# Four probability buffers instead of two for the later attention query blocks, with new waits in the bias step

A Trainium2 kernel in raw Bass, reviewed for correctness before it was run.

## The reference

~~~python
import math
import jax, jax.numpy as jnp
from jax import lax
import numpy as np
D_MODEL = 1024
BATCH = 1
SEQ = 512
DEPTH = 1
DEC_BATCH = 8
DEC_SEQ = 8
PAST_LEN = 2048
PAGE_SIZE = 128
ATT_WIDTH = D_MODEL // 2
SSM_WIDTH = D_MODEL - ATT_WIDTH
HEAD_DIM = 64
N_HEADS = ATT_WIDTH // HEAD_DIM
BRANCHES = ((128, 1), (512, 4), (2048, 16))
MAX_WINDOW = 2048
BLK = 128
SSM_GROUP = 16
N_SSM_GROUPS = SSM_WIDTH // SSM_GROUP
SSM_STATE = 64
DT_MIN = 0.001
DT_MAX = 0.1
PEER_HEADS = 8
N_KEYS = 128
N_EXPERTS = N_KEYS * N_KEYS
PEER_TOPK = 16
D_KEY = 256
PEER_BLOCK = 128
PLE_DIM = 256
ALPHA = (2 * DEPTH) ** 0.25
BETA = (8 * DEPTH) ** -0.25
LN_EPS = 1e-5
kernel_name = "hybrid_s5_dilated_peer_decoder_step"
def _alibi_slopes():
    return 2.0 ** (-8.0 * jnp.arange(1, N_HEADS + 1, dtype=jnp.float32) / N_HEADS)
def _layer_norm(x, g, b):
    xf = x.astype(jnp.float32)
    mu = jnp.mean(xf, -1, keepdims=True)
    var = jnp.mean(jnp.square(xf - mu), -1, keepdims=True)
    return ((xf - mu) * lax.rsqrt(var + LN_EPS)).astype(x.dtype) * g + b
def _rms_norm(x, g):
    xf = x.astype(jnp.float32)
    return (xf * lax.rsqrt(jnp.mean(xf * xf, -1, keepdims=True) + LN_EPS)).astype(x.dtype) * g
def _in_proj(x, w_in, b_in):
    B, T, _ = x.shape
    proj = x @ w_in + b_in
    q, k, v, u = jnp.split(proj, [ATT_WIDTH, 2 * ATT_WIDTH, 3 * ATT_WIDTH], axis=-1)
    heads = lambda t: t.reshape(B, T, N_HEADS, HEAD_DIM)
    return heads(q), heads(k), heads(v), u.reshape(B, T, N_SSM_GROUPS, SSM_GROUP)
def _dilated_branch_prompt(q, k, v, window, dilation, slopes):
    B, S, H, E = q.shape
    L = S // dilation
    steps = window // dilation
    nb = -(-L // BLK)
    Lp = nb * BLK
    def to_sub(t):
        t = t.reshape(B, L, dilation, H, E).transpose(0, 2, 1, 3, 4)
        t = jnp.pad(t, ((0, 0), (0, 0), (0, Lp - L), (0, 0), (0, 0)))
        return t.reshape(B, dilation, nb, BLK, H, E)
    def with_prev(t):
        prev = jnp.pad(t[:, :, :-1], ((0, 0), (0, 0), (1, 0), (0, 0), (0, 0), (0, 0)))
        return jnp.concatenate([prev, t], axis=3)
    qs = to_sub(q)
    kk = with_prev(to_sub(k))
    vv = with_prev(to_sub(v))
    s = jnp.einsum('bdnqhe,bdnkhe->bdnhqk', qs, kk).astype(jnp.float32) * (E ** -0.5)
    qi = jnp.arange(BLK)[:, None]
    kj = jnp.arange(2 * BLK)[None, :]
    delta = qi - kj + BLK
    jglob = jnp.arange(nb)[:, None, None] * BLK - BLK + kj[None]
    valid = (delta >= 0) & (delta <= steps) & (jglob >= 0)
    bias = -slopes[:, None, None] * (dilation * delta).astype(jnp.float32)
    s = jnp.where(valid[None, None, :, None], s + bias[None, None, None], -jnp.inf)
    lse = jax.nn.logsumexp(s, axis=-1)
    p = jnp.exp(s - lse[..., None])
    o = jnp.einsum('bdnhqk,bdnkhe->bdnqhe', p.astype(vv.dtype), vv)
    o = o.reshape(B, dilation, Lp, H, E)[:, :, :L].transpose(0, 2, 1, 3, 4).reshape(B, S, H, E)
    lse = lse.transpose(0, 1, 2, 4, 3).reshape(B, dilation, Lp, H)[:, :, :L]
    lse = lse.transpose(0, 2, 1, 3).reshape(B, S, H)
    return o, lse
def _dilated_branch_sample(q, kc, vc, window, dilation, slopes):
    B, T, H, E = q.shape
    W = kc.shape[1] - T
    steps = window // dilation
    m = jnp.arange(steps + 1)
    rows = W + jnp.arange(T)[:, None] - dilation * m[None, :]
    valid = rows >= 0
    rows = jnp.maximum(rows, 0)
    kg = jnp.take(kc, rows, axis=1)
    vg = jnp.take(vc, rows, axis=1)
    s = jnp.einsum('bthe,btmhe->bhtm', q, kg).astype(jnp.float32) * (E ** -0.5)
    bias = -slopes[:, None, None] * (dilation * m).astype(jnp.float32)[None, None, :]
    s = jnp.where(valid[None, None], s + bias, -jnp.inf)
    lse = jax.nn.logsumexp(s, axis=-1)
    p = jnp.exp(s - lse[..., None])
    o = jnp.einsum('bhtm,btmhe->bthe', p.astype(vg.dtype), vg)
    return o, lse.transpose(0, 2, 1)
def _merge_branches(outs, lses):
    w = jax.nn.softmax(jnp.stack(lses, 0), axis=0)
    return jnp.einsum('rbth,rbthe->bthe', w.astype(outs[0].dtype), jnp.stack(outs, 0))
def _attn_prompt(q, k, v):
    slopes = _alibi_slopes()
    outs, lses = [], []
    for window, dilation in BRANCHES:
        o, l = _dilated_branch_prompt(q, k, v, window, dilation, slopes)
        outs.append(o)
        lses.append(l)
    return _merge_branches(outs, lses)
def _attn_sample(q, kc, vc):
    slopes = _alibi_slopes()
    outs, lses = [], []
    for window, dilation in BRANCHES:
        o, l = _dilated_branch_sample(q, kc, vc, window, dilation, slopes)
        outs.append(o)
        lses.append(l)
    return _merge_branches(outs, lses)
def _ssm(u, h0_re, h0_im, lam_re, lam_im, log_dt, b_re, b_im, c_re, c_im, d_skip):
    f32 = jnp.float32
    dt = jnp.exp(log_dt.astype(f32))[:, None]
    lr, li = lam_re.astype(f32), lam_im.astype(f32)
    mag = jnp.exp(lr * dt)
    a_re = mag * jnp.cos(li * dt)
    a_im = mag * jnp.sin(li * dt)
    den = lr * lr + li * li
    nr = a_re - 1.0
    z_re = (nr * lr + a_im * li) / den
    z_im = (a_im * lr - nr * li) / den
    uf = u.astype(f32)
    bu_re = jnp.einsum('btgp,gnp->btgn', uf, b_re.astype(f32))
    bu_im = jnp.einsum('btgp,gnp->btgn', uf, b_im.astype(f32))
    x_re = z_re * bu_re - z_im * bu_im
    x_im = z_re * bu_im + z_im * bu_re
    h0r, h0i = h0_re.astype(f32), h0_im.astype(f32)
    x_re = x_re.at[:, 0].add(a_re * h0r - a_im * h0i)
    x_im = x_im.at[:, 0].add(a_re * h0i + a_im * h0r)
    def combine(e1, e2):
        a1r, a1i, b1r, b1i = e1
        a2r, a2i, b2r, b2i = e2
        return (a2r * a1r - a2i * a1i, a2r * a1i + a2i * a1r,
                a2r * b1r - a2i * b1i + b2r, a2r * b1i + a2i * b1r + b2i)
    elems = (jnp.broadcast_to(a_re, x_re.shape), jnp.broadcast_to(a_im, x_re.shape), x_re, x_im)
    _, _, h_re, h_im = lax.associative_scan(combine, elems, axis=1)
    y = (jnp.einsum('btgn,gpn->btgp', h_re, c_re.astype(f32))
         - jnp.einsum('btgn,gpn->btgp', h_im, c_im.astype(f32))
         + d_skip.astype(f32) * uf)
    return y, h_re[:, -1], h_im[:, -1]
def _peer(h, w_pq, sub_keys1, sub_keys2, peer_u, peer_v):
    B, T, D = h.shape
    x = h.reshape(B * T, D)
    n = x.shape[0]
    nblk = -(-n // PEER_BLOCK)
    x = jnp.pad(x, ((0, nblk * PEER_BLOCK - n), (0, 0))).reshape(nblk, PEER_BLOCK, D)
    def block(xb):
        q = (xb @ w_pq).reshape(PEER_BLOCK, PEER_HEADS, 2, D_KEY // 2)
        s1 = jnp.einsum('thk,nk->thn', q[:, :, 0], sub_keys1).astype(jnp.float32)
        s2 = jnp.einsum('thk,nk->thn', q[:, :, 1], sub_keys2).astype(jnp.float32)
        v1, i1 = lax.top_k(s1, PEER_TOPK)
        v2, i2 = lax.top_k(s2, PEER_TOPK)
        cand = (v1[..., :, None] + v2[..., None, :]).reshape(PEER_BLOCK, PEER_HEADS, PEER_TOPK * PEER_TOPK)
        sc, ci = lax.top_k(cand, PEER_TOPK)
        e = (jnp.take_along_axis(i1, ci // PEER_TOPK, -1) * N_KEYS
             + jnp.take_along_axis(i2, ci % PEER_TOPK, -1))
        g = jax.nn.softmax(sc, axis=-1)
        u = peer_u[e]
        v = peer_v[e]
        a = jax.nn.gelu(jnp.einsum('td,thkd->thk', xb, u).astype(jnp.float32))
        return jnp.einsum('thk,thkd->td', (g * a).astype(v.dtype), v)
    out = lax.map(block, x)
    return out.reshape(-1, D)[:n].reshape(B, T, D)
def _layer_tail(x, att, ssm_y, p, w_glu, b_glu, g_att_out, g_ssm_out, w_out, b_out,
                ln1_g, ln1_b, w_pq, sub_keys1, sub_keys2, peer_u, peer_v,
                w_ple, w_ple_gate, ln2_g, ln2_b):
    B, T, _ = x.shape
    z = jax.nn.gelu(ssm_y.reshape(B, T, SSM_WIDTH)).astype(x.dtype)
    ssm_out = z * jax.nn.sigmoid(z @ w_glu + b_glu)
    mixed = jnp.concatenate([_rms_norm(att.reshape(B, T, ATT_WIDTH), g_att_out),
                             _rms_norm(ssm_out, g_ssm_out)], axis=-1)
    h = _layer_norm(ALPHA * x + mixed @ w_out + b_out, ln1_g, ln1_b)
    ple = jax.nn.sigmoid(h @ w_ple_gate) * (p @ w_ple)
    ffn = _peer(h, w_pq, sub_keys1, sub_keys2, peer_u, peer_v)
    return _layer_norm(ALPHA * h + ffn + ple, ln2_g, ln2_b)
def setup_inputs(seed: int = 0) -> dict:
    key = jax.random.key(seed)
    ks = jax.random.split(key, 36)
    f32 = jnp.float32
    nrm = lambda i, shape, scale=1.0: scale * jax.random.normal(ks[i], shape, f32)
    w_buf = min(MAX_WINDOW, PAST_LEN)
    L = DEPTH
    col_scale = jnp.concatenate([jnp.ones((2 * ATT_WIDTH,), f32), jnp.full((ATT_WIDTH,), BETA, f32),
                                 jnp.ones((SSM_WIDTH,), f32)])
    return {
        "x_prompt": nrm(0, (BATCH, SEQ, D_MODEL)),
        "x_sample": nrm(1, (DEC_BATCH, DEC_SEQ, D_MODEL)),
        "cache_k": nrm(2, (L, DEC_BATCH, w_buf, N_HEADS, HEAD_DIM)),
        "cache_v": nrm(3, (L, DEC_BATCH, w_buf, N_HEADS, HEAD_DIM), BETA),
        "state_ssm_re": nrm(4, (L, DEC_BATCH, N_SSM_GROUPS, SSM_STATE), 0.5),
        "state_ssm_im": nrm(5, (L, DEC_BATCH, N_SSM_GROUPS, SSM_STATE), 0.5),
        "p_prompt": nrm(6, (L, BATCH, SEQ, PLE_DIM)),
        "p_sample": nrm(7, (L, DEC_BATCH, DEC_SEQ, PLE_DIM)),
        "w_in": nrm(8, (L, D_MODEL, 3 * ATT_WIDTH + SSM_WIDTH), D_MODEL ** -0.5) * col_scale,
        "b_in": nrm(9, (L, 3 * ATT_WIDTH + SSM_WIDTH), 0.02),
        "lam_re": -0.5 + nrm(10, (L, N_SSM_GROUPS, SSM_STATE), 0.01),
        "lam_im": jnp.pi * jnp.arange(SSM_STATE, dtype=f32) + nrm(11, (L, N_SSM_GROUPS, SSM_STATE), 0.01),
        "log_dt": jax.random.uniform(ks[12], (L, N_SSM_GROUPS), f32, math.log(DT_MIN), math.log(DT_MAX)),
        "ssm_b_re": nrm(13, (L, N_SSM_GROUPS, SSM_STATE, SSM_GROUP), (2 * SSM_GROUP) ** -0.5),
        "ssm_b_im": nrm(14, (L, N_SSM_GROUPS, SSM_STATE, SSM_GROUP), (2 * SSM_GROUP) ** -0.5),
        "ssm_c_re": nrm(15, (L, N_SSM_GROUPS, SSM_GROUP, SSM_STATE), (2 * SSM_STATE) ** -0.5),
        "ssm_c_im": nrm(16, (L, N_SSM_GROUPS, SSM_GROUP, SSM_STATE), (2 * SSM_STATE) ** -0.5),
        "ssm_d": nrm(17, (L, N_SSM_GROUPS, SSM_GROUP)),
        "w_glu": nrm(18, (L, SSM_WIDTH, SSM_WIDTH), SSM_WIDTH ** -0.5),
        "b_glu": nrm(19, (L, SSM_WIDTH), 0.02),
        "g_att_out": 1.0 + nrm(20, (L, ATT_WIDTH), 0.02),
        "g_ssm_out": 1.0 + nrm(21, (L, SSM_WIDTH), 0.02),
        "w_out": nrm(22, (L, D_MODEL, D_MODEL), BETA * D_MODEL ** -0.5),
        "b_out": nrm(23, (L, D_MODEL), 0.02),
        "ln1_g": 1.0 + nrm(24, (L, D_MODEL), 0.02),
        "ln1_b": nrm(25, (L, D_MODEL), 0.02),
        "w_pq": nrm(26, (L, D_MODEL, PEER_HEADS * D_KEY), D_MODEL ** -0.5),
        "sub_keys1": nrm(27, (L, N_KEYS, D_KEY // 2), (D_KEY // 2) ** -0.5),
        "sub_keys2": nrm(28, (L, N_KEYS, D_KEY // 2), (D_KEY // 2) ** -0.5),
        "peer_u": nrm(29, (L, N_EXPERTS, D_MODEL), D_MODEL ** -0.5),
        "peer_v": nrm(30, (L, N_EXPERTS, D_MODEL), BETA),
        "w_ple": nrm(31, (L, PLE_DIM, D_MODEL), PLE_DIM ** -0.5),
        "w_ple_gate": nrm(32, (L, D_MODEL, D_MODEL), D_MODEL ** -0.5),
        "ln2_g": 1.0 + nrm(33, (L, D_MODEL), 0.02),
        "ln2_b": nrm(34, (L, D_MODEL), 0.02),
    }
def reference(x_prompt, x_sample, cache_k, cache_v, state_ssm_re, state_ssm_im, p_prompt, p_sample,
              w_in, b_in, lam_re, lam_im, log_dt, ssm_b_re, ssm_b_im, ssm_c_re, ssm_c_im, ssm_d,
              w_glu, b_glu, g_att_out, g_ssm_out, w_out, b_out, ln1_g, ln1_b,
              w_pq, sub_keys1, sub_keys2, peer_u, peer_v, w_ple, w_ple_gate, ln2_g, ln2_b):
    yp, ys = x_prompt, x_sample
    w_keep = min(MAX_WINDOW, x_prompt.shape[1])
    kp_l, vp_l, srp_l, sip_l, ks_l, vs_l, srs_l, sis_l = [], [], [], [], [], [], [], []
    for i in range(DEPTH):
        ssm_params = (lam_re[i], lam_im[i], log_dt[i], ssm_b_re[i], ssm_b_im[i],
                      ssm_c_re[i], ssm_c_im[i], ssm_d[i])
        tail_params = (w_glu[i], b_glu[i], g_att_out[i], g_ssm_out[i], w_out[i], b_out[i],
                       ln1_g[i], ln1_b[i], w_pq[i], sub_keys1[i], sub_keys2[i], peer_u[i], peer_v[i],
                       w_ple[i], w_ple_gate[i], ln2_g[i], ln2_b[i])
        q, k, v, u = _in_proj(yp, w_in[i], b_in[i])
        att = _attn_prompt(q, k, v)
        h0 = jnp.zeros((yp.shape[0], N_SSM_GROUPS, SSM_STATE), jnp.float32)
        sy, hr, hi = _ssm(u, h0, h0, *ssm_params)
        kp_l.append(k[:, -w_keep:])
        vp_l.append(v[:, -w_keep:])
        srp_l.append(hr)
        sip_l.append(hi)
        yp = _layer_tail(yp, att, sy, p_prompt[i], *tail_params)
        q, k, v, u = _in_proj(ys, w_in[i], b_in[i])
        kc = jnp.concatenate([cache_k[i].astype(k.dtype), k], axis=1)
        vc = jnp.concatenate([cache_v[i].astype(v.dtype), v], axis=1)
        att = _attn_sample(q, kc, vc)
        sy, hr, hi = _ssm(u, state_ssm_re[i], state_ssm_im[i], *ssm_params)
        ks_l.append(k)
        vs_l.append(v)
        srs_l.append(hr)
        sis_l.append(hi)
        ys = _layer_tail(ys, att, sy, p_sample[i], *tail_params)
    return (yp, ys, jnp.stack(kp_l), jnp.stack(vp_l), jnp.stack(srp_l), jnp.stack(sip_l),
            jnp.stack(ks_l), jnp.stack(vs_l), jnp.stack(srs_l), jnp.stack(sis_l))
_drawn_inputs = setup_inputs
def setup_inputs(seed=0):
    import zlib
    import numpy as np
    out = dict(_drawn_inputs(seed))
    spreads = {}
    factors = {'lam_re': 4.061,
     'b_glu': 4.82,
     'g_att_out': 2.884,
     'g_ssm_out': 2.812,
     'ln2_g': 2.831,
     'ln2_b': 2.852}
    for name, (base, spread) in spreads.items():
        noise = np.random.default_rng([zlib.crc32(name.encode()), seed]).standard_normal(out[name].shape)
        drawn = base * np.exp(spread * noise) if base else spread * noise
        out[name] = __import__('jax').numpy.asarray(drawn.astype(out[name].dtype))
    for name, factor in factors.items():
        out[name] = (out[name] * factor).astype(out[name].dtype)
    return out
~~~

## The kernel before

This version passed the check below.

Parts that the change does not touch are left out, as marked.

~~~python
from contextlib import ExitStack
import numpy as np
import concourse.bass as bass
from concourse import mybir
F32 = mybir.dt.float32
U32 = mybir.dt.uint32
ALU = mybir.AluOpType
ACT = mybir.ActivationFunctionType
AX = mybir.AxisListType
P = 128
D = 1024
DC = D // P
AW = 512
CT = AW // P
NH, HD = 8, 64
SEQ, NB, NT = 512, 8, 8
ST = NB * NT
TOK = SEQ + ST
QB = SEQ // P
BLOCKS = QB + 1
PAST = 2048
BRANCHES = ((128, 1), (512, 4), (2048, 16))
NG, GC, NS = 32, 16, 64
SJ = NG * NS // P
COLD = (PAST - 512) // 2
NK = COLD + 512
KT = NK // P
SK = NK + ST
PLE = 256
PH, PK = 8, 16
EXP = PH * PK
NKEY = 128
ALPHA = 2.0 ** 0.25
EPS = 1e-5
RING = 8
HALF = RING // 2
PAIR = 2
TG = 32
SG = P // TG
STEPS = QB * EXP + EXP // 2
TWO_PI = 2.0 * np.pi
TP_HI = 6.28125
TP_LO = TWO_PI - TP_HI
FIRST_BANKS = 1024
WIDE = [2 * P, 2 * P + ST]
ROUND = 1.5 * 2.0 ** 23
NEG = -3.0e38
# ... lines 48 to 84 left out
PART_SLOT = [0, 1, 3, 2]
PIECES = ([("u", c, x) for x in range(2) for c in range(CT)] + [(kind, c, 0) for kind in "qk" for c in range(CT)]
          + [("v", 0, 0)] + [(kind, c, 1) for kind in "qk" for c in range(CT)] + [("v", b, 0) for b in range(1, BLOCKS)])
FIRST_V = 4 * CT
LAST_V = len(PIECES) - 1
ATT_STEP = 5
POOL_FROM = 9
UNITS = [(qb, h) for qb in range(QB) for h in range(NH)]
def order_of_front():
# ... lines 94 to 98 left out
    for n in range(steps + 1):
        k = n - ATT_STEP
        now = [2 * k, 2 * k + 1] if 0 <= k < NH // 2 else []
        was = [2 * k - 2, 2 * k - 1] if 1 <= k <= NH // 2 else []
        p = pieces.get(n, [])
        following = [("ssm_in", n + 1, s) for s in range(4)] if n + 1 < steps else []
# ... lines 105 to 116 left out
        if n in (12, 13):
            order += following + [("ssm_out", n - 1)] + parts
        elif n == 14:
            order += [("ssm_out", 13)] + following
        elif n < 15:
            order += [("turn_probs", i) for i in now[0:1]] + following[1:2]
            order += [("invert", i) for i in now] + [("copy_pt", i) for i in now[0:1]]
# ... lines 124 to 165 left out
FRONT = order_of_front()
BLOCK_PAIRS = EXP // PAIR
ATT_AT = 1
GLU_AT = 7
PROJECT_AT = 35
LOOK_AT = 54
DECODE_AT = 138
DECODE_PAIRS = 7
SAMPLE_AT = DECODE_AT + DECODE_PAIRS * (NB - 1) + 13
SAMPLE_PICK_AT = SAMPLE_AT + 20
GATE_AT = SAMPLE_PICK_AT + 24
GATE_PAIRS = 7
FINISHED = [2, 0, 1, 3, 4]
def order_of_work():
# ... lines 180 to 186 left out
    at[GLU_AT + 3 * (QB - 1)].append(("take_sums",))
    for k in range((QB - 1) * NH // 2):
        two = [NH + 2 * k, NH + 2 * k + 1]
        qb = two[0] // NH
        t = ATT_AT + 2 * k
        for p, what in ((0, "scores"), (2, "bias"), (3, "exps"), (3, "turn_probs"), (5, "copy_pt"), (5, "invert"),
                        (6, "values"), (8, "norm_out")):
            at[t + p] += [(what, i) for i in two]
        if two[1] % NH == NH - 1:
            at[t + 9].append(("squares", qb))
            at[t + 10].append(("turn_att", qb))
# ... lines 198 to 296 left out
        if b < QB:
            at[t + 9].append(("finish", b, 0))
            at[t + 10].append(("finish_root", b))
            at[t + 11].append(("finish", b, 1))
    for b in range(1, BLOCKS):
        for n in range(8 if b < QB else 4):
            at[BLOCK_PAIRS * b - 3 + n // 2].append(("spread", b, n))
            at[BLOCK_PAIRS * b - 2 + n // 2].append(("spread_out", b, n))
    order = []
    done = 0
    for p in range(total + 1):
        if at[p] or p % BLOCK_PAIRS in (0, 4, 60, 61, 62, 63) or p == total:
            if p > done:
                order.append(("experts", done, p))
            done = p
            order += at[p]
    return order + [("finish_last",), ("finish_root", QB)]
ORDER = order_of_work()
def build(nc, A):
    ctx = ExitStack()
    with ctx:
        def sb(name, shape, dt=F32):
            return ctx.enter_context(nc.sbuf_tensor(name, shape, dt))
        def sem(name):
            return ctx.enter_context(nc.semaphore(name))
        W = sb("W", [P, 4, 4096])
        R = sb("R", [P, 16384])
        E = sb("E", [P, 19456])
        Wf = W[:, :, :].rearrange("p a b -> p (a b)")
        def view(base, at, *dims):
            n = int(np.prod(dims))
            v = base[:, at:at + n]
            if len(dims) == 2:
                v = v.rearrange("p (a b) -> p a b", a=dims[0])
            if len(dims) == 3:
                v = v.rearrange("p (a b c) -> p a b c", a=dims[0], b=dims[1])
            return v
        ident = sb("ident", [P, P])
        iota = sb("iota", [P, PK])
        ones = sb("ones", [P, 2])
        cols = sb("cols", [P, 28])
        qcols = sb("qcols", [P, CT])
        ssq = sb("ssq", [P, 2, BLOCKS])
        mv = sb("mv", [P, BLOCKS, 2])
        rstd = sb("rstd", [P, BLOCKS])
        stats = sb("stats", [P, 12])
        lnrow = sb("lnrow", [P, 4])
        lam = sb("lam", [P, 3, SJ])
        sm = sb("sm", [P, 20, SJ])
        small = sb("small", [P, 16])
        tif = sb("tif", [P, 4, PK])
        h0 = sb("h0", [P, 2, SJ, NB])
        xT = [view(E, 0, DC, WIDE[0]), view(E, DC * WIDE[0], DC, WIDE[1])]
        qT = view(E, 5120, CT, SEQ)
        uT = view(E, 7168, CT, SEQ)
        mixT = view(E, 5120, DC, SEQ)
        kT = view(E, 9216, CT, SEQ)
        vS = view(E, 11264, QB, AW)
        qS = view(E, 13312, CT, ST)
        kS = view(E, 13568, CT, ST)
        zS = view(E, 13824, CT, ST)
        vSs = view(E, 14080, AW)
        pbias = view(E, 14592, NH, SEQ)
        sg_first = view(Wf, 10240, CT, P)
        sq_first = view(Wf, 10752, CT, P)
        pbuf_rest = view(E, 1024, 2, SEQ)
        pt_rest = view(E, 2048, 2, SEQ)
        atok_rest = view(E, 3072, AW)
        junk_rest = view(E, 3584, AW // 2)
        hB = [view(E, D * b, D) for b in range(QB)] + [view(E, 13312, D)]
        hT = view(E, 4096, DC, P)
        mixS = view(E, 4096, DC, ST)
        keysT = view(E, 18688, 2, NKEY)
        tv = view(E, 18944, 4, PK)
        ti = view(E, 19008, 4, PK).bitcast(U32)
        sc = view(E, 19072, 2, PK)
        ci = view(E, 19104, 2, PK).bitcast(U32)
        cab = view(E, 19136, 2, 2 * PK).bitcast(U32)
        cabf = view(E, 19200, 2, 2 * PK)
        e12 = view(E, 19264, 2, 2 * PK)
        gx = view(E, 19328, 2, PK)
        gsm = view(E, 19360, 2)
        eg = view(E, 19362, 2, 2 * PK)
        hrep = view(Wf, 0, SG, D)
        wsel = view(Wf, 8192, RING, TG)
        egall = view(Wf, 8448, 2, STEPS + 2 * RING)
        alpha_wide = view(Wf, 9920, P + P // 2)
        alpha_of = [alpha_wide[:, 0:P], alpha_wide[:, P // 2:P + P // 2]]
        dots = view(Wf, 9760, 2, HALF)
        gel = view(Wf, 9768, 2, HALF)
        wts = view(Wf, 9776, 2, HALF)
        stage = view(Wf, 9784, 2, HALF).bitcast(U32)
        fold = view(Wf, 9792, P)
        sS = [view(Wf, 10240 + 512 * i, 4, NKEY) for i in range(2)] + [
            view(Wf, 14336 + 512 * i, 4, NKEY) for i in range(2)]
        ybuf = view(Wf, 10240, D)
        cand = view(Wf, 11264, 2, 256)
        oh = view(Wf, 11776, 2 * PK, PK)
        sw = view(Wf, 11776, 256)
        rows1 = view(Wf, 12288, 3, D)
        keep = [view(Wf, 12288, D), view(Wf, 13312, D)]
        qpT = view(Wf, 15360, 2, 512)
        tc = view(R, 0, SJ, P)
        ts = view(R, 2048, SJ, P)
        tm = view(R, 4096, 2, 4, P)
        Csc = view(R, 5120, SJ, 2, 32)
        vrow = view(R, 6144, AW)
        pbuf_first = view(R, 6656, 2, P)
        pt_first = view(R, 6912, 2, P)
        atok_first = view(R, 7168, AW)
        junk_first = view(R, 7680, AW // 2)
        Bt = view(R, 8192, CT, 2, P)
        Craw = view(R, 9216, SJ, 2, 32)
        rr = [view(R, 10240 + 512 * i, 4, P) for i in range(4)]
        turned = [[view(R, 12288 + 2048 * n + 512 * c, 4, P) for c in range(4)] for n in range(2)]
        wt = [view(R, 12288 + 1024 * i, 1024) for i in range(4)]
        sg_rest = view(Wf, 12288, CT, SEQ - P)
        sq_rest = view(Wf, 13824, CT, P)
        ring = [view(R, 2 * D * ((r + RING - 2) % RING), 2 * D) for r in range(RING)]
        xs = [view(Wf, 8192 + 1024 * i, SJ, ST) for i in range(2)]
        poolt1 = view(Wf, 10240, SJ, ST)
        poolt2 = view(Wf, 11264, SJ, ST)
        glu = view(Wf, 8192, CT, AW)
        wout_first = [view(Wf, 0, DC, 512), view(Wf, 4096, DC, 512)]
        wout = [view(E, 9216, DC, 512), view(E, 14592, DC, 512)]
        early = [view(E, 1024, 6, 512), view(R, 7168, 2, 512)]
        parts_of = [[None, view(Wf, 4096, DC, 512), None, view(R, 8192, DC, 512)]]
        parts_of += [[view(Wf, 4096, DC, 512), view(E, 9216, DC, 512), view(E, 14592, DC, 512),
                      view(E, 5120, DC, 512)]] * (QB - 1)
        parts_of.append([view(Wf, 4096, DC, 512), view(E, 5120, DC, 512), view(E, 9216, DC, 512),
                         view(E, 14592, DC, 512)])
# ... lines 428 to 447 left out
        bank = ctx.enter_context(nc.psum_tensor("bank", [P, 8, 512], F32))
# ... lines 449 to 458 left out
        in_gate, in_rows2, in_keys, in_fold = sem("in_gate"), sem("in_rows2"), sem("in_keys"), sem("in_fold")
        in_hrep, laid_too = sem("in_hrep"), sem("laid_too")
        in_pq = [sem(f"in_pq{i}") for i in range(4)]
        ysem, outs, kv_left = sem("ysem"), sem("outs"), sem("kv_left")
        os_zero, so_copied, so_turned = sem("os_zero"), sem("so_copied"), sem("so_turned")
        put_done, bu_step, v_put = sem("put_done"), sem("bu_step"), sem("v_put")
        tm_set, im_turned, csc_set, craw_set, qcols_set = (
            sem(n) for n in ("tm_set", "im_turned", "csc_set", "craw_set", "qcols_set"))
        zs_ready, sglu_full, ssig_ready, smixed, satt = (
            sem(n) for n in ("zs_ready", "sglu_full", "ssig_ready", "smixed", "satt"))
        proj_full = sem("proj_full")
        dve_chain, act_chain, pool_chain = sem("dve_chain"), sem("act_chain"), sem("pool_chain")
        trig_arg, trig_done, exp_done = sem("trig_arg"), sem("trig_done"), sem("exp_done")
        ssm_exp_in = sem("ssm_exp_in")
        tables_done = sem("tables_done")
        sc_full, sc_biased, p_ready, p_turned, pt_ready, o_full, o_normed, inverted = (
            sem(n) for n in ("sc_full", "sc_biased", "p_ready", "p_turned", "pt_ready", "o_full", "o_normed",
                             "inverted"))
        at_full, at_done = sem("at_full"), sem("at_done")
        bu_full, bu_used, hs_ready, y_full, y_used = (
            sem(n) for n in ("bu_full", "bu_used", "hs_ready", "y_full", "y_used"))
        ones_set, qblk_zero, qblk_set = sem("ones_set"), sem("qblk_zero"), sem("qblk_set")
        sbu_full, sbu_used, sx_ready, sy_full, sy_used = (
            sem(n) for n in ("sbu_full", "sbu_used", "sx_ready", "sy_full", "sy_used"))
        ss_full, ss_biased, sp_exp, sp_ready, sp_turned, spt_ready, so_full, so_used = (
            sem(n) for n in ("ss_full", "ss_biased", "sp_exp", "sp_ready", "sp_turned", "spt_ready", "so_full", "so_used"))
        z_ready, glu_full, sig_ready, mixed, sq_full, ssq_ready = (
            sem(n) for n in ("z_ready", "glu_full", "sig_ready", "mixed", "sq_full", "ssq_ready"))
        out_full, out_used, var_ready, ln_root, h_ready = (
            sem(n) for n in ("out_full", "out_used", "var_ready", "ln_root", "h_ready"))
        ht_full, ht_ready, gate_full, gate_sig, gate_used = (
            sem(n) for n in ("ht_full", "ht_ready", "gate_full", "gate_sig", "gate_used"))
        cneg_set, ss_first, carried = sem("cneg_set"), sem("ss_first"), sem("carried")
        alpha_set, asc_ready = sem("alpha_set"), sem("asc_ready")
        pq_full, pq_ready, s_full, s_ready, s_used = (
            sem(n) for n in ("pq_full", "pq_ready", "s_full", "s_ready", "s_used"))
        gx_ready, gexp_done, picked, laid = (sem(n) for n in ("gx_ready", "gexp_done", "picked", "laid"))
        spread_full, hrep_ready = sem("spread_full"), sem("hrep_ready")
        staged, granted, slot_free, dotted, gelued, weighed, diagonal = (
            sem(n) for n in ("staged", "granted", "slot_free", "dotted", "gelued", "weighed", "diagonal"))
        landed = [sem(f"landed{r}") for r in range(RING)]
        y_var, y_root, y_made = sem("y_var"), sem("y_root"), sem("y_made")
        acc_used, first_half_summed = sem("acc_used"), sem("first_half_summed")
        last_moved = sem("last_moved")
        half_full, half_used, at_squared = sem("half_full"), sem("half_used"), sem("at_squared")
        sums_taken, rms_root_done = sem("sums_taken"), sem("rms_root_done")
        def part_rows(b, c, k):
            if b == 0 and c % 2 == 0:
                return early[k // 6][:, k % 6, :]
            return parts_of[b][c][:, k, :]
        def part_loads(b, c):
            return (1, 2, 2, 2, 3)[b] + (1 if c % 2 == 0 else 0)
        def piece_bank(n):
            return n % 4 if n <= FIRST_V else 3
        def wait_put(engine, n):
            v = [kind for kind, _, _ in PIECES[:n + 1]].count("v")
            engine.wait_ge(put_done, n + 1 - v)
            if v:
                engine.wait_ge(v_put, v)
        def wait_made(engine, kind, c, b):
            if kind == "v":
                wait_put(engine, PIECES.index(("v", b, 0)))
            else:
                wait_put(engine, PIECES.index((kind, c, 0 if b < 2 else 1)))
        def pbuf(i):
            return pbuf_first[:, i % 2, :] if i < NH else pbuf_rest[:, i % 2, :]
        def ptS(i):
            return pt_first[:, i % 2, :] if i < NH else pt_rest[:, i % 2, :]
        def atok(qb):
            return atok_first if qb == 0 else atok_rest
        def score_bank(i):
            return i % 2 if i < NH else 6 + i % 2
        def turn_bank(i):
            return 2 if i < NH else i % 2
        def o_of(i):
            return bank[:, 4 if i < NH else 2, HD * (i % 2):HD * (i % 2) + HD]
        def gate_banks(b, half):
            return 2 * ((FINISHED.index(b) + half + 1) % 2)
        def half_banks(half):
            return (0, 1) if half else (6, 7)
        def at_bank(qb):
            return 2 if qb == 0 else 3
        def lay_half(copy, b, c, x):
            _, m = tokens_of(b)
            groups = m // TG
            first, last_g = (0, 8 * PK) if b == QB else (2, 30)
            for j in range(x * groups // 2, (x + 1) * groups // 2):
                for s in range(SG):
                    g0, g1 = max(8 * c, first), min(8 * c + 8, last_g)
                    c0 = b * EXP + g0 * groups + j
                    last = copy(egall[TG * s:TG * s + TG, :, c0:c0 + (g1 - g0 - 1) * groups + 1:groups],
                                eg[TG * j:TG * j + TG, :, 8 * s + g0 - 8 * c:8 * s + g1 - 8 * c])
                    if c in (0, 3) and b < QB:
                        g0 = 0 if c == 0 else last_g
                        c0 = b * EXP + g0 * groups + HALF * (j // 2) + j % 2
                        last = copy(egall[TG * s:TG * s + TG, :, c0:c0 + 3:2],
                                    eg[TG * j:TG * j + TG, :, 8 * s + g0 - 8 * c:8 * s + g0 - 8 * c + first])
            return last
        block = ctx.enter_context(nc.Block())
        @block.sync
        def _(sp):
            def load(dst, src, s):
                sp.dma_start(dst, src).then_inc(s, 16)
            def eight(w):
                return w.rearrange("p (c n) -> p c n", c=DC)
            def load_early(c):
                load(early[0], eight(A["w_pq"][c])[:, 0:6, :], in_pq[c])
                load(early[1], eight(A["w_pq"][c])[:, 6:8, :], in_pq[c])
            def rows(b):
                t0, n = tokens_of(b)
                load(hB[b][0:n, :], A["x_rows"][t0:t0 + n, :], in_xr)
            load(W[:, PART_SLOT[3], 0:D], A["w_in"][3][:, 0:D], in_w_first)
            load(xT[0], A["xT0"], in_x[0])
            load(lam[:, :, :], A["lam"], in_lam)
            load(cols[:, :], A["cols"], in_cols)
            load(W[:, PART_SLOT[3], D:4 * D], A["w_in"][3][:, D:4 * D], in_w[3])
            load(xT[1], A["xT1"], in_x[1])
            load(Craw, A["Ct"], in_ssm)
            load(h0[:, :, :, :], A["h0"], in_ssm)
            load(Bt, A["Bt"], in_Bt)
            load(ident[:, :], A["ident"], in_const)
            load(iota[:, :], A["iota"], in_const)
            load(W[:, PART_SLOT[0], :], A["w_in"][0], in_w[0])
            load(vrow, A["vrow"], in_vrow)
            load(W[:, PART_SLOT[1], :], A["w_in"][1], in_w[1])
            load(W[:, PART_SLOT[2], :], A["w_in"][2], in_w[2])
            load(pbias, A["pbias"], in_pb)
            load(keysT, A["keysT"], in_keys)
            sp.wait_ge(proj_full, FIRST_V + 1 + CT)
            load(wout_first[0], eight(A["w_out"][0]), in_out[0])
            sp.wait_ge(proj_full, FIRST_V + 1 + 2 * CT)
            load(wout_first[1], eight(A["w_out"][1]), in_out[1])
            wait_made(sp, "k", CT - 1, QB - 1)
            sp.dma_start(A["k_out"][:, :, 0:SEQ], kT).then_inc(kv_left, 16)
            sp.dma_start(A["k_out"][:, :, SEQ:TOK], kS).then_inc(kv_left, 16)
            sp.wait_ge(sy_full, 1)
            load(glu, A["glu"], in_glu)
# ... lines 596 to 611 left out
            for j in range(SG):
                for n in range(SG):
                    load(hrep[TG * n:TG * n + TG, j, :], hB[0][TG * j:TG * j + TG, :], in_hrep)
            sp.wait_ge(pq_full, 1)
            load_early(2)
            sp.wait_ge(carried, 4 * QB)
# ... lines 618 to 621 left out
            load(fold, A["fold"], in_fold)
            sp.wait_ge(pq_full, 2)
            load(parts_of[1][0], eight(A["w_pq"][0]), in_pq[0])
            sp.wait_ge(o_full, len(UNITS))
# ... lines 626 to 647 left out
            def values(b):
# ... lines 649 to 651 left out
                load(vcS[1], A["vc"][b][:, 6:KT, :], in_vc)
            sp.wait_ge(pq_full, 4 * QB)
            keys(0)
            load(sbias[0:ST], A["sbias"], in_sb)
# ... lines 656 to 676 left out
            load(parts_of[QB][3], eight(A["w_pq"][3]), in_pq[3])
            sp.wait_ge(pq_full, 4 * QB + 2)
            load(w_gate[0], eight(A["w_gate"][0]), in_gate)
            load(rows2, A["rows2"], in_rows2)
            sp.wait_ge(pq_full, 4 * QB + 3)
            load(w_gate[1], eight(A["w_gate"][1]), in_gate)
            sp.wait_ge(pq_full, 4 * QB + 4)
            load(ple, A["w_ple"], in_gate)
            load(pT, A["pT"], in_gate)
# ... lines 686 to 773 left out
        def _(pe):
            mm = nc.tensor.matmul
            def piece(n):
                kind, c, x = PIECES[n]
                part = "qkvu".index(kind)
                if n == 0:
                    pe.wait_ge(in_w_first, 16)
                    pe.wait_ge(in_x[0], 16)
                elif n == 1:
                    pe.wait_ge(in_w[3], 16)
                elif n == CT:
                    pe.wait_ge(in_x[1], 16)
                elif n in (2 * CT, 3 * CT, FIRST_V):
                    pe.wait_ge(in_w[part], 16)
                if 4 <= n <= FIRST_V:
                    wait_put(pe, n - 4)
                elif n > FIRST_V:
                    wait_put(pe, n - 1 if n > FIRST_V + 1 else n - 2)
                if n == len(PIECES) - 1:
# ... lines 793 to 809 left out
            def scores(i):
                qb, h = UNITS[i]
                p0, c = 64 * (h % 2), h // 2
                if i == 0:
                    wait_put(pe, FIRST_V)
                if i == NH:
                    pe.wait_ge(sig_ready, QB)
                if i >= 2:
# ... lines 818 to 820 left out
            def turn_probs(i):
                qb, _ = UNITS[i]
                pe.wait_ge(p_ready, i + 1)
                if i < NH:
                    if i >= 1:
                        pe.wait_ge(pt_ready, i)
                else:
                    pe.wait_ge(pt_ready, i - 1)
                if i == NH:
                    pe.wait_ge(pq_ready, 4)
                    pe.wait_ge(s_ready, 4)
                for k in range(qb + 1):
                    last = nc.tensor.transpose(bank[:, turn_bank(i), k * P:k * P + P],
                                               pbuf(i)[:, k * P:k * P + P], ident[:, :])
                last.then_inc(p_turned, 1)
            def values(i):
                qb, h = UNITS[i]
# ... lines 838 to 844 left out
            def turn_att(qb):
                pe.wait_ge(o_normed, NH * (qb + 1))
                pe.wait_ge(pt_ready, NH * (qb + 1))
                if qb == 1:
                    pe.wait_ge(sums_taken, 1)
# ... lines 850 to 920 left out
            def glu_block(b):
                pe.wait_ge(z_ready, b + 1)
                if b == 1:
                    pe.wait_ge(ssq_ready, 1)
                    pe.wait_ge(o_normed, NH)
                else:
                    pe.wait_ge(sig_ready, b)
# ... lines 928 to 932 left out
            def sums_first():
                pe.wait_ge(mixed, 1)
                pe.wait_ge(ones_set, 1)
                pe.wait_ge(o_normed, NH)
                for c in range(CT):
                    last = mm(bank[:, 4, 2 * HD:2 * HD + 1], sq_first[:, c, :], ones[:, 0:1], start=(c == 0),
# ... lines 939 to 946 left out
            def free(n, c):
                pe.wait_ge(pq_full, c + 1)
                if c == 0:
                    pe.wait_ge(y_full, 4 * QB)
                    pe.wait_ge(carried, 4 * QB)
                pe.sem_inc(slot_free, n)
            def project_first(n):
                half, part = divmod(n, 2)
                if n == 0:
                    pe.wait_ge(sc_biased, NH)
                    pe.wait_ge(at_done, 1)
                    pe.wait_ge(mixed, 1)
# ... lines 959 to 1107 left out
            def ask(b, c, x):
# ... lines 1109 to 1126 left out
                if x == asked(b) - 1:
                    last.then_inc(pq_full, 1)
            def match(b, c):
                _, m = tokens_of(b)
# ... lines 1131 to 1156 left out
            def experts(p0, p1):
# ... lines 1158 to 1161 left out
                if p0 * PAIR == b * EXP:
                    if b == 0:
                        pe.wait_ge(alpha_set, 1)
                        pe.wait_ge(sig_ready, QB)
                    elif b == 2:
                        pe.wait_ge(acc_used, 1)
                    elif b >= 3:
                        pe.wait_ge(hrep_ready, spread_count(b + 1))
                    mm(acc(0, 0, m), alpha_of[0][0:m, 0:m], hB[b][0:m, 0:512], start=True, stop=False,
# ... lines 1171 to 1218 left out
        def _(act):
# ... lines 1220 to 1271 left out
            def copy_pt(i):
                qb, _ = UNITS[i]
                n = P * (qb + 1)
                act.wait_ge(p_turned, i + 1)
                if i >= 2:
                    act.wait_ge(o_full, i - 1)
# ... lines 1278 to 1286 left out
            def squares(qb):
                act.wait_ge(o_normed, NH * (qb + 1))
                junk = junk_first if qb == 0 else junk_rest
                link(f(junk, atok(qb)[:, 0:AW // 2], ACT.Square,
# ... lines 1291 to 1293 left out
            def att_out(qb):
                act.wait_ge(at_full, qb + 1)
                act.wait_ge(sc_full, NH * (qb + 1))
                for c in range(CT):
                    last = f(mixT[:, c, qb * P:qb * P + P], bank[:, at_bank(qb), c * P:c * P + P], ACT.Copy,
# ... lines 1299 to 1355 left out
            def copy_ht(b, n, first=0):
                _, m = tokens_of(b)
                act.wait_ge(ht_full, n + 1)
                if 1 <= n <= BLOCKS:
                    act.wait_ge(pq_full, 4 * n)
                elif n > BLOCKS:
                    act.wait_ge(gate_full, 2 * (n - BLOCKS))
                src = bank[:, first:first + 2, :].rearrange("p a (b t) -> p (a b) t", b=4)
# ... lines 1364 to 1375 left out
            def ask_out(b, c):
                _, m = tokens_of(b)
                n = 4 * b + c
                act.wait_ge(pq_full, n + 1)
                if n >= 2:
                    act.wait_ge(s_full, n - 1)
# ... lines 1382 to 1465 left out
        def _(dve):
# ... lines 1467 to 1486 left out
            link(tsc(kk, th, float(1 / TWO_PI), ROUND, ALU.mult, ALU.add))
            link(tsc(kk, kk, ROUND, None, ALU.subtract))
            link(stt(th, kk, -TP_HI, th, ALU.mult, ALU.add))
            link(stt(th, kk, -float(TP_LO), th, ALU.mult, ALU.add))
            tsc(th, th, -3.1415925, 3.1415925, ALU.max, ALU.min).then_inc(trig_arg, 1)
            dve.wait_ge(trig_done, 1)
            dve.wait_ge(exp_done, 2)
            tt(sm[:, 0, :], sm[:, 3, :], sm[:, 8, :], ALU.mult)
            link(tt(sm[:, 1, :], sm[:, 3, :], sm[:, 7, :], ALU.mult))
            tt(sm[:, 18, :], lam[:, 0, :], lam[:, 0, :], ALU.mult)
            tt(sm[:, 19, :], lam[:, 1, :], lam[:, 1, :], ALU.mult)
            link(tsc(sm[:, 9, :], sm[:, 0, :], -1.0, None, ALU.add))
            link(tt(sm[:, 18, :], sm[:, 18, :], sm[:, 19, :], ALU.add))
            link(nc.vector.reciprocal(sm[:, 12, :], sm[:, 18, :]))
            tt(sm[:, 10, :], sm[:, 9, :], lam[:, 0, :], ALU.mult)
            tt(sm[:, 11, :], sm[:, 1, :], lam[:, 0, :], ALU.mult)
            tt(sm[:, 18, :], sm[:, 1, :], lam[:, 1, :], ALU.mult)
            link(tt(sm[:, 19, :], sm[:, 9, :], lam[:, 1, :], ALU.mult))
            tt(sm[:, 10, :], sm[:, 10, :], sm[:, 18, :], ALU.add)
            link(tt(sm[:, 11, :], sm[:, 11, :], sm[:, 19, :], ALU.subtract))
            tt(sm[:, 10, :], sm[:, 10, :], sm[:, 12, :], ALU.mult)
            link(tt(sm[:, 11, :], sm[:, 11, :], sm[:, 12, :], ALU.mult))
            def wide(k, n):
                return sm[:, k, :].unsqueeze(2).broadcast_to([P, SJ, n])
            dve.wait_ge(in_cols, 16)
            tsc(qcols[:, :], cols[:, 0:CT], HD ** -0.5, None, ALU.mult).then_inc(qcols_set, 1)
            dve.wait_ge(in_ssm, 16 * 2)
            c4 = [w[:, 0:512].rearrange("p (a b) -> p a b", b=32) for w in wt]
            tt(c4[0], Craw[:, :, 0, :], wide(10, 32), ALU.mult)
            tt(c4[1], Craw[:, :, 1, :], wide(11, 32), ALU.mult)
            tt(c4[2], Craw[:, :, 0, :], wide(11, 32), ALU.mult)
            link(tt(c4[3], Craw[:, :, 1, :], wide(10, 32), ALU.mult))
            tt(Csc[:, :, 0, :], c4[0], c4[1], ALU.subtract)
            tt(Csc[:, :, 1, :], c4[2], c4[3], ALU.add).then_inc(csc_set, 1)
            dve.wait_ge(csc_set, 1)
            tsc(Craw[:, :, 1, :], Craw[:, :, 1, :], -1.0, None, ALU.mult).then_inc(craw_set, 1)
            nc.vector.memset(tc[:, :, 0:1], 1.0)
            nc.vector.memset(ts[:, :, 0:1], 0.0)
            nc.vector.tensor_copy(sm[:, 12, :], sm[:, 8, :])
            nc.vector.memset(tm[:, :, :, 0:1].rearrange("p a b c -> p (a b) c"), 0.0)
            link(nc.vector.tensor_copy(sm[:, 13, :], sm[:, 7, :]))
            n = 1
            while n < P:
                w = [x[:, 0:SJ * n].rearrange("p (a b) -> p a b", b=n) for x in wt]
                tt(w[0], tc[:, :, 0:n], wide(12, n), ALU.mult)
                tt(w[1], ts[:, :, 0:n], wide(13, n), ALU.mult)
                tt(w[2], tc[:, :, 0:n], wide(13, n), ALU.mult)
                link(tt(w[3], ts[:, :, 0:n], wide(12, n), ALU.mult))
                tt(tc[:, :, n:2 * n], w[0], w[1], ALU.subtract)
                tt(ts[:, :, n:2 * n], w[2], w[3], ALU.add)
                tt(sm[:, 18, :], sm[:, 12, :], sm[:, 12, :], ALU.mult)
                tt(sm[:, 19, :], sm[:, 13, :], sm[:, 13, :], ALU.mult)
                link(tt(sm[:, 9, :], sm[:, 12, :], sm[:, 13, :], ALU.mult))
                tt(sm[:, 12, :], sm[:, 18, :], sm[:, 19, :], ALU.subtract)
                link(tsc(sm[:, 13, :], sm[:, 9, :], 2.0, None, ALU.mult))
                n *= 2
            nc.vector.memset(small[:, :], 0.0)
            link(nc.vector.memset(ssq[:, :, :], 1.0))
            nc.vector.tensor_copy(sm[:, 9, :], sm[:, 0, :]).then_inc(tables_done, 1)
            def add_bias(i):
                qb, h = UNITS[i]
                m = P * (qb + 1)
                if i == 0:
                    dve.wait_ge(in_pb, 16)
                dve.wait_ge(sc_full, i + 1)
                if i >= 2:
                    dve.wait_ge(p_turned, i - 1)
                link(nc.vector.tensor_tensor_reduce(
                    pbuf(i)[:, 0:m], bank[:, score_bank(i), 0:m], pbias[:, h, SEQ - m:SEQ], 1.0, NEG,
                    ALU.add, ALU.max, small[:, 2 + i % 2:3 + i % 2]))
                tsc(small[:, i % 2:i % 2 + 1], small[:, 2 + i % 2:3 + i % 2], -1.0, None, ALU.mult).then_inc(sc_biased, 1)
            def invert(i):
                dve.wait_ge(p_ready, i + 1)
                if i >= 4:
                    dve.wait_ge(o_normed, i - 3)
                nc.vector.reciprocal(small[:, 12 + i % 4:13 + i % 4], small[:, 4 + i % 4:5 + i % 4]).then_inc(
                    inverted, 1)
            def keep_squares(qb):
                dve.wait_ge(at_done, qb + 1)
                tt(ssq[:, 0, qb:qb + 1], small[:, 8 + 2 * (qb % 2):9 + 2 * (qb % 2)],
                   small[:, 9 + 2 * (qb % 2):10 + 2 * (qb % 2)], ALU.add)
            def flat(x):
                return x.rearrange("p a b -> p (a b)")
            def scan(n):
                b, q = divmod(n, 4)
                j = slice(4 * q, 4 * q + 4)
                c_, s_ = tc[:, j, :], ts[:, j, :]
                re = bank[:, 6, :].rearrange("p (a t) -> p a t", t=P)
                im = bank[:, 7, :].rearrange("p (a t) -> p a t", t=P)
                t1, t2, t3, t4 = rr
                p_rc, p_is, p_rs, p_ic = turned[n % 2]
                dve.wait_ge(bu_full, n + 1)
                if n >= 1:
                    dve.wait_ge(im_turned, n)
                tt(t1, re, c_, ALU.mult)
                m12 = mark(tt(t2, im, s_, ALU.mult))
                tt(t3, im, c_, ALU.mult)
                tt(t4, re, s_, ALU.mult).then_inc(bu_used, 1)
                after(m12)
                m_re = mark(tt(t1, t1, t2, ALU.add))
                dve.wait_ge(bu_used, n + 1)
                m_im = mark(tt(t3, t4, t3, ALU.subtract))
                if b > 0:
                    dve.wait_ge(carried, n - 3)
                    after(m_re)
                    m_re = mark(tt(t1[:, :, 0], t1[:, :, 0], sm[:, 16, j], ALU.add))
                    after(m_im)
                    m_im = mark(tt(t3[:, :, 0], t3[:, :, 0], sm[:, 17, j], ALU.subtract))
                dve.wait_ge(tm_set, n + 1)
                m = flat(tm[:, n % 2, :, :])
                after(m_re)
                m_re = mark(nc.vector.tensor_tensor_scan(flat(t2), m, flat(t1), 0.0, ALU.mult, ALU.add))
                after(m_im)
                m_im = mark(nc.vector.tensor_tensor_scan(flat(t4), m, flat(t3), 0.0, ALU.mult, ALU.add))
                if n >= 2:
                    dve.wait_ge(y_full, n - 1)
                    dve.wait_ge(carried, n - 1)
                after(m_re)
                tt(p_rc, t2, c_, ALU.mult)
                after(m_im)
                stt(p_rs, t2, -1.0, s_, ALU.mult, ALU.mult).then_inc(hs_ready, 1)
                if n < POOL_FROM:
                    tt(p_is, t4, s_, ALU.mult)
                    tt(p_ic, t4, c_, ALU.mult).then_inc(im_turned, 1)
            def skip_term(n):
                b, q = divmod(n, 4)
                dve.wait_ge(y_full, n + 1)
                stt(uT[:, q, b * P:b * P + P], uT[:, q, b * P:b * P + P], cols[:, 24 + q:25 + q],
                    bank[:, 5, 0:P], ALU.mult, ALU.add).then_inc(y_used, 1)
            def s_set():
                dve.wait_ge(pq_full, 4 * QB)
                nc.vector.memset(oS, 0.0).then_inc(os_zero, 1)
                nc.vector.memset(qblk.rearrange("p a b c -> p (a b c)"), 0.0).then_inc(qblk_zero, 1)
# ... lines 1620 to 1934 left out
def layouts(i):
    sq = {k: np.asarray(v) for k, v in i.items()}
    x = np.concatenate([sq["x_prompt"].reshape(SEQ, D), sq["x_sample"].reshape(ST, D)])
    p = np.concatenate([sq["p_prompt"].reshape(SEQ, PLE), sq["p_sample"].reshape(ST, PLE)])
    order = cache_order()
    b_in = sq["b_in"][0]
# ... lines 1941 to 1978 left out
    a["uv"] = np.concatenate([sq["peer_u"][0], sq["peer_v"][0]], axis=1)
    slopes = 2.0 ** (-8.0 * np.arange(1, NH + 1) / NH)
    d = np.arange(P)[:, None] - np.arange(SEQ)[None, :] + (SEQ - P)
    a["pbias"] = np.stack([bias_of(d, s) for s in slopes], axis=1)
    t = np.arange(NT)
    cache_d = PAST + t[:, None] - order[None, :NK]
    own = t[:, None] - t[None, :]
    sb = np.full((NH, NT, NK + NB * ST), -1.0e30, np.float32)
    for h, s in enumerate(slopes):
        sb[h, :, :NK] = bias_of(cache_d, s)
# ... lines 1989 to 1992 left out
    a["fold"] = np.tile(np.eye(TG, dtype=np.float32), (SG, SG))
    a["iota"] = spread(np.arange(PK, dtype=np.float32))
    return {k: np.ascontiguousarray(v) for k, v in a.items()}
def kernel(**inputs):
# ... lines 1997 to 2000 left out
    A = {n: nc.dram_tensor("d_" + n, v.shape, mybir.dt.from_np(v.dtype), kind="ExternalInput").ap() for n, v in arrays.items()}
    made = {"y": (TOK, D), "k_out": (P, CT, TOK), "v_out": (TOK, AW), "stp_out": (P, 2, SJ), "sts_out": (P, 2, SJ, NB)}
    for n, shape in made.items():
        A[n] = nc.dram_tensor("d_" + n, shape, F32, kind="ExternalOutput").ap()
# ... lines 2005 to 2010 left out
    sts = r["sts_out"].transpose(1, 3, 2, 0).reshape(2, 1, NB, NG, NS)
    return (y[:SEQ].reshape(1, SEQ, D), y[SEQ:].reshape(NB, NT, D),
            k[:SEQ].reshape(1, 1, SEQ, NH, HD), v[:SEQ].reshape(1, 1, SEQ, NH, HD),
            stp[0], stp[1],
            k[SEQ:].reshape(1, NB, NT, NH, HD), v[SEQ:].reshape(1, NB, NT, NH, HD),
            sts[0], sts[1])
~~~

## The change

The attention units of query blocks 1 to 3 run between expert pairs, and the vector engine's bias step used to wait for the transposes of the unit two back before it could reuse a probability buffer. The change gives these units four buffers: the old two at E 1024 and two more in the space of `hT`, which is idle after block 0's query projections. The reuse wait is relaxed to the unit four back. One wait on `pq_full` keeps the first write into the `hT` space behind block 0's last read of it.

~~~diff
--- before.py
+++ after.py
@@ -358,9 +358,9 @@
         vSs = view(E, 14080, AW)
         pbias = view(E, 14592, NH, SEQ)
         sg_first = view(Wf, 10240, CT, P)
         sq_first = view(Wf, 10752, CT, P)
-        pbuf_rest = view(E, 1024, 2, SEQ)
+        pbuf_rest = [view(E, at + SEQ * i, SEQ) for at in (1024, 4096) for i in range(2)]
         pt_rest = view(E, 2048, 2, SEQ)
         atok_rest = view(E, 3072, AW)
         junk_rest = view(E, 3584, AW // 2)
         hB = [view(E, D * b, D) for b in range(QB)] + [view(E, 13312, D)]
@@ -520,9 +520,9 @@
                 wait_put(engine, PIECES.index(("v", b, 0)))
             else:
                 wait_put(engine, PIECES.index((kind, c, 0 if b < 2 else 1)))
         def pbuf(i):
-            return pbuf_first[:, i % 2, :] if i < NH else pbuf_rest[:, i % 2, :]
+            return pbuf_first[:, i % 2, :] if i < NH else pbuf_rest[i % 4]
         def ptS(i):
             return pt_first[:, i % 2, :] if i < NH else pt_rest[:, i % 2, :]
         def atok(qb):
             return atok_first if qb == 0 else atok_rest
@@ -1548,10 +1548,14 @@
                 m = P * (qb + 1)
                 if i == 0:
                     dve.wait_ge(in_pb, 16)
                 dve.wait_ge(sc_full, i + 1)
-                if i >= 2:
+                if i >= NH + 2:
+                    dve.wait_ge(p_turned, i - 3)
+                elif i >= 2:
                     dve.wait_ge(p_turned, i - 1)
+                if i == NH + 2:
+                    dve.wait_ge(pq_full, 4)
                 link(nc.vector.tensor_tensor_reduce(
                     pbuf(i)[:, 0:m], bank[:, score_bank(i), 0:m], pbias[:, h, SEQ - m:SEQ], 1.0, NEG,
                     ALU.add, ALU.max, small[:, 2 + i % 2:3 + i % 2]))
                 tsc(small[:, i % 2:i % 2 + 1], small[:, 2 + i % 2:3 + i % 2], -1.0, None, ALU.mult).then_inc(sc_biased, 1)
~~~

## The check

The check is the build for the chip, then a run in the instruction-level simulator with its race detector on. The run must end, and the outputs must be finite and agree with the reference within bounds. The ways it can end:

A. it passes
B. a data race: two accesses to the same memory (SBUF, PSUM or DRAM) that nothing orders, a PSUM bank conflict among them
C. a semaphore race: a wait that different increments can meet, or an increment or clear that is not ordered with a wait and can change what the wait sees
D. deadlock or hang: instructions wait on each other for ever, whether the build finds the cycle, the simulator stops, or the run times out
E. NaN or inf turns up in an output or on the way
F. wrong values: finite, but they differ from the reference by more than the check allows
G. a read of memory that was never written or still holds another tile's data, or an access out of bounds
H. the build refuses the kernel: no space, an operand or instruction that the hardware rules do not allow, or a check of the builder such as low-precision accumulation
I. the chip stops the program with an error

## The review, before the run

**New addresses.** `pbuf_rest[0..3]` starts at E 1024, 1536, 4096 and 4608. The upper two exactly cover `hT = view(E, 4096, DC, P)`, words 4096 to 5119. `mixT` begins at 5120 and `pt_rest`/`atok_rest`/`junk_rest` lie in 2048 to 3839, so there is no overlap there. `mixS` shares the space but belongs to the decode and sample stages, from `DECODE_AT` = 138 on, long after attention ends near pair 31.

**Taking over `hT`.** Units 8, 9, 10, 11 use slots 0, 1, 2, 3. Unit 10 = NH + 2 is therefore the first write at 4096, and it waits `pq_full >= 4`, block 0's four asks. `copy_ht` uses the same count before it rewrites `hT`. There is no deadlock: `turn_probs(8)` already waits `pq_ready` 4, so those asks come earlier on PE.

**Giving `hT` back.** Units 30 and 31 are turned at pair 1 + 22 + 3 = 26. Block 1's `copy_ht` waits `ht_full >= 2`, which PE raises later in its own order. Safe.

**Probability slots.** Unit i reuses the slot of i-4, and `p_turned >= i-3` means that unit has been transposed. Unit 12 waits for 9, which covers unit 8. Units 8 and 9 keep the old wait. Correct.

**Score banks, `ptS`, sums.** Score banks still have two slots; the bank read by `add_bias(i-2)` has its own count, `sc_biased`. `copy_pt` still waits `o_full`. Sums and inverses in `small` have four slots. `invert` of pair k (t+5) precedes the bias of pair k+2 (t+6) on DVE, so sum reuse stays ordered.

**Negated maximum: least trust.** `add_bias` also writes `small[:, i % 2:i % 2 + 1]`, which still has two slots. Its consumer must be the ACT exponential of unit i, released by `sc_biased`. The old `p_turned >= i-1` protected this column as well: `turn_probs(i-2)` waits `p_ready >= i-1`, so `exps(i-2)` had already read its bias. The new `p_turned >= i-3` proves only that `exps(i-4)` is done.

Take units 8 and 10 with `ATT_AT = 1`:
- Bias 8 sits at pair 3, and `exps`/`turn_probs` 8 at pair 4.
- Scores 10 sit at pair 3 and bias 10 at pair 5.
- `invert(8)`, which waits `p_ready`, sits at pair 6, after bias 10 on DVE.
- Scores 10 precede `turn_probs(8)` on PE, so `sc_full >= 11` says nothing of `exps(8)`.
- `p_turned >= 7` and `pq_full >= 4` are older still.

Bias 10 then writes `small[:, 0:1]` while ACT may still have to read it for unit 8. The same holds for each unit from 10 to 31 against the unit two back.

The only other route is the expert segment between pairs 4 and 5. If DVE there waits for a gelu that ACT issues after `exps(8)`, the pair is ordered by accident. Gelu buffers come in halves of four steps (two pairs), and pair 4 opens a half. The gelu of the finished half most naturally stands in ACT's stream before `at[4]`. That code is not shown, so this suspicion is not fully closed. PE's ring release looks too far ahead to help.

**Values.** A wrong shift cancels if the same shift enters the exponentials and their sum, so the numbers could agree even when the overwrite happens. The race detector is the likely witness, not the comparison.

**Other.** No new PSUM use, no new dtype. Each slot is 512 columns, and m is at most 512. `pq_full` shows only PE increments, and monotone waits, so a semaphore race is unlikely.

Chances: A 25%, B 66%, C 2%, D 2%, E 1%, F 2%, G 1%, H 1%, I 0%.

Forecast: B

## The result

The version failed with a data race.

~~~text
RaceCondition: Single-core race (core 0)
WRITE(small) without proper synchronization with prior op READ(small) which is Activation instruction #213, but this WRITE is only synchronized with Activation instructions through #206.
Prior Instruction I-5959 : ACT Activation wait:S[sc_biased]>=9 out=[dt.float32@E_set+1024:[[19456, 128], [1, 256]], dt.float32@small_set+4:[[16, 128], [1, 1]]] in=[dt.float32@E_set+1024:[[19456, 128], [1, 256]], dt.float32@small_set:[[16, 128], [1, 1]], 1, 0] func=ActivationFunctionType.Exp  update:S[p_ready]++1
Current Instruction I-10765 : DVE TensorScalarPtr wait:S[dve_chain]>=233 out=[dt.float32@small_set:[[16, 128], [1, 1]]] in=[dt.float32@small_set+2:[[16, 128], [1, 1]], -1] op0=AluOpType.mult reverse0=False op1=AluOpType.bypass reverse1=False apply_transpose=False is_tensor_scalar_addr=False is_scalar_tensor_tensor=False is_tensor_tensor_scan=False negate_second_output=False  update:S[sc_biased]++1
~~~

## The repair

A later version passed the same check. Against the failing version:

~~~diff
--- before.py
+++ after.py
@@ -1545,18 +1545,19 @@
             nc.vector.tensor_copy(sm[:, 9, :], sm[:, 0, :]).then_inc(tables_done, 1)
             def add_bias(i):
                 qb, h = UNITS[i]
                 m = P * (qb + 1)
                 if i == 0:
                     dve.wait_ge(in_pb, 16)
                 dve.wait_ge(sc_full, i + 1)
                 if i >= NH + 2:
                     dve.wait_ge(p_turned, i - 3)
+                    dve.wait_ge(p_ready, i - 1)
                 elif i >= 2:
                     dve.wait_ge(p_turned, i - 1)
                 if i == NH + 2:
                     dve.wait_ge(pq_full, 4)
                 link(nc.vector.tensor_tensor_reduce(
                     pbuf(i)[:, 0:m], bank[:, score_bank(i), 0:m], pbias[:, h, SEQ - m:SEQ], 1.0, NEG,
                     ALU.add, ALU.max, small[:, 2 + i % 2:3 + i % 2]))
                 tsc(small[:, i % 2:i % 2 + 1], small[:, 2 + i % 2:3 + i % 2], -1.0, None, ALU.mult).then_inc(sc_biased, 1)
             def invert(i):
~~~

## Why

**The fault.** The change gave the probability buffers four slots but left the negated maximum with two. `add_bias(i)` ends with `tsc(small[:, i % 2:i % 2 + 1], small[:, 2 + i % 2:3 + i % 2], -1.0, None, ALU.mult).then_inc(sc_biased, 1)`, so units i and i-2 write the same column. Between the two writes, the scalar engine's exponential of unit i-2 reads that column as its bias.

The old wait, `dve.wait_ge(p_turned, i - 1)`, covered this column as well as the buffer. `turn_probs(i-2)` waits `p_ready` at i-1, and the exponential itself raises `p_ready`. The new wait, `dve.wait_ge(p_turned, i - 3)`, reaches back only to unit i-4. That matches the four buffers but not the two columns.

**The units in the message.**
- The prior instruction waits `S[sc_biased]>=9`, writes 256 columns at `E_set+1024`, puts its sum at `small_set+4` and raises `p_ready`. This is the exponential of unit 8: 8 + 1 = 9, block 1 has 2 × 128 columns, slot 0 is at 1024, and 4 + 8 % 4 = 4. Its bias is `small_set`, column 0.
- The current instruction is the negation from `small_set+2` into `small_set`, so its unit is even. Unit 12 and later wait `p_turned` at 9 or more, which already implies the exponential of unit 8. The only even unit left after 8 is 10.

**The order of events.** With `ATT_AT = 1`, the bias of units 8 and 9 stands at pair 3, their exponentials at pair 4, and the bias of units 10 and 11 at pair 5. `invert(8)`, the next visible DVE wait that would cover the exponential of unit 8, stands at pair 6.

For unit 10, `add_bias` waits for these counts from other engines:
- `sc_full` at 11. PE issues the scores of unit 10 at pair 3, before `turn_probs(8)`, so this says nothing of the exponential of unit 8.
- `p_turned` at 7, which proves nothing past the exponential of unit 6.
- `pq_full` at 4, which belongs to block 0's queries.

None of these requires Activation #213. The tool says that DVE was synchronized only through #206, so the omitted expert work supplied no ordering either. The message is about `small`, not about the new buffers.

**The repair.** The one added line, `dve.wait_ge(p_ready, i - 1)`, removes the fault. For unit 10 it waits for 9, the count that the exponential of unit 8 raises on completion. The same arithmetic covers every unit from 10 to 31 against the unit two back. Units 8 and 9 keep the old branch.

This is a cure, because it orders the overwrite after the actual read. It adds no cycle: the exponentials of units 8 and 9 precede the bias of unit 10 in the schedule, and the later version passed.

The repair leaves the rest of the change alone. `p_turned` at i-3 still guards buffer reuse, and `pq_full` at 4 still guards the `hT` space. The new wait also stays weaker than the old one, since DVE waits for the exponential and not for the transpose after it. Four columns for the negated maximum could be another way out (not run), but the printed code already uses all sixteen columns of `small`.

**Not settled.** The report names one pair of instructions. Whether any of units 11 to 31 was ordered by omitted code in the failing version is not shown. The report also does not show whether the values would have differed.

## On a chip

It could do harm on a chip: the engines run in parallel and only semaphores order them, as the Trainium skill's "Trainium Architecture — The Big Picture" says, so a late scalar engine could use unit 10's negated maximum for unit 8. The tool message shows the sum coming from the same exponential, so a wrong shift that stays constant along the row would largely cancel, short of overflow or underflow, if the omitted output step divides by that sum. Nothing shown settles what an overwrite during the instruction would do.

## The review in hindsight

The forecast of B was right, and the place it trusted least was the place the tool named. The deciding step was to ask what else the old wait had protected: "The old `p_turned >= i-1` protected this column as well". It then compared the two-slot column of `small` with the four-slot buffers and worked out units 8 and 10 pair by pair, which are the units the message describes.

It left open an accidental ordering through the expert segment between pairs 4 and 5. That was fair, because the code is not printed. The run closed it: DVE was synchronized only through Activation #206, short of #213.

"The same holds for each unit from 10 to 31" goes beyond the run, which shows one pair, though no printed wait of `add_bias` orders those pairs directly.

## What to carry to other kernels

When a buffer gets more slots and its reuse wait is relaxed to match, list everything else that the old wait ordered, including small per-trip scalars that still have the old slot count. For each such scalar, name every reader and find the semaphore that the reader itself raises on completion. Here the buffer needed the transpose of four units back, while the bias column needed the exponential of two units back. Those are two waits on two semaphores.
